# A change to a kernel

A Trainium2 kernel in raw Bass. Each change is traced through the code before it is run; then its result is given, and at the end why.

## The inputs

From the reference program:

~~~python
D_MODEL = 1024
BATCH = 1
SEQ = 2048
DEPTH = 1
DEC_BATCH = 8
DEC_SEQ = 4
PAST_LEN = 16384
PAGE_SIZE = 128
ML_HEADS = 4
ML_DK = D_MODEL // 8
ML_DV = D_MODEL // 8
ML_WIDTH = ML_HEADS * ML_DV
ML_CHUNK = 64
GATE_SOFTCAP = 15.0
SWA_HEADS = 8
SWA_KV_HEADS = 2
SWA_HD = D_MODEL // 16
SWA_GROUP = SWA_HEADS // SWA_KV_HEADS
SWA_WIDTH = SWA_HEADS * SWA_HD
WINDOW = 128
REL_BUCKETS = 32
REL_MAX_DIST = 128
MIX_WIDTH = ML_WIDTH + SWA_WIDTH
D_FF = -(-8 * D_MODEL // (3 * 256)) * 256
ALPHA = (2.0 * DEPTH) ** 0.25
BETA = (8.0 * DEPTH) ** -0.25
LN_EPS = 1e-5
NORM_EPS = 1e-6
NEG_INF = -1e30
IN_SIZES = (ML_HEADS * ML_DK, ML_HEADS * ML_DK, ML_WIDTH, ML_WIDTH, ML_HEADS, ML_HEADS,
            SWA_WIDTH, SWA_KV_HEADS * SWA_HD, SWA_KV_HEADS * SWA_HD)
VALUE_COL_GROUPS = (2, 8)
IN_COLS = sum(IN_SIZES)
kernel_name = "hymba_mlstm_swa_sink_step"
_drawn_inputs = setup_inputs
def setup_inputs(seed: int = 0) -> dict:
    key = jax.random.key(seed)
    ks = jax.random.split(key, 20)
    f32 = jnp.float32
    def nrm(k, shape, s):
        return jax.random.normal(k, shape, f32) * s
    wb = min(WINDOW, PAST_LEN)
    col_scale = jnp.concatenate([jnp.full((n,), BETA if i in VALUE_COL_GROUPS else 1.0, f32)
                                 for i, n in enumerate(IN_SIZES)])
    return {
        "x_prompt": nrm(ks[0], (BATCH, SEQ, D_MODEL), 1.0),
        "x_sample": nrm(ks[1], (DEC_BATCH, DEC_SEQ, D_MODEL), 1.0),
        "state_mlstm_C": nrm(ks[2], (DEPTH, DEC_BATCH, ML_HEADS, ML_DK, ML_DV), 0.05),
        "state_mlstm_n": nrm(ks[3], (DEPTH, DEC_BATCH, ML_HEADS, ML_DK), 0.1),
        "state_mlstm_m": nrm(ks[4], (DEPTH, DEC_BATCH, ML_HEADS), 1.0),
        "cache_swa_k": nrm(ks[5], (DEPTH, DEC_BATCH, wb, SWA_KV_HEADS, SWA_HD), 1.0),
        "cache_swa_v": nrm(ks[6], (DEPTH, DEC_BATCH, wb, SWA_KV_HEADS, SWA_HD), BETA),
        "w_in": nrm(ks[7], (DEPTH, D_MODEL, IN_COLS), D_MODEL ** -0.5) * col_scale,
        "b_igate": nrm(ks[8], (DEPTH, ML_HEADS), 0.1),
        "b_fgate": jnp.linspace(3.0, 6.0, ML_HEADS, dtype=f32)[None] + nrm(ks[9], (DEPTH, ML_HEADS), 0.1),
        "ml_norm_g": 1.0 + nrm(ks[10], (DEPTH, ML_WIDTH), 0.02),
        "swa_sinks": nrm(ks[11], (DEPTH, SWA_HEADS), 0.5),
        "rel_bias": nrm(ks[12], (REL_BUCKETS, SWA_HEADS), 0.1),
        "w_out": nrm(ks[13], (DEPTH, MIX_WIDTH, D_MODEL), BETA * MIX_WIDTH ** -0.5),
        "ln1_g": 1.0 + nrm(ks[14], (DEPTH, D_MODEL), 0.02),
        "ln1_b": nrm(ks[15], (DEPTH, D_MODEL), 0.02),
        "w_ffn_in": nrm(ks[16], (DEPTH, D_MODEL, 2 * D_FF), BETA * D_MODEL ** -0.5),
        "w_ffn_out": nrm(ks[17], (DEPTH, D_FF, D_MODEL), BETA * D_FF ** -0.5),
        "ln2_g": 1.0 + nrm(ks[18], (DEPTH, D_MODEL), 0.02),
        "ln2_b": nrm(ks[19], (DEPTH, D_MODEL), 0.02),
    }
def setup_inputs(seed=0):
    import zlib
    import numpy as np
    out = dict(_drawn_inputs(seed))
    spreads = {}
    factors = {'ml_norm_g': 24.666,
     'swa_sinks': 200.0,
     'rel_bias': 110.453,
     'ln1_g': 7.837,
     'ln1_b': 7.769,
     'ln2_g': 24.083,
     'ln2_b': 23.638}
    for name, (base, spread) in spreads.items():
        noise = np.random.default_rng([zlib.crc32(name.encode()), seed]).standard_normal(out[name].shape)
        drawn = base * np.exp(spread * noise) if base else spread * noise
        out[name] = jnp.asarray(drawn.astype(out[name].dtype))
    for name, factor in factors.items():
        out[name] = (out[name] * factor).astype(out[name].dtype)
    return out
~~~

## The kernel

This version passes the check below. Parts that the changes do not touch are left out, as marked.

~~~python
from contextlib import ExitStack
import numpy as np
import concourse.bass as bass
from concourse import mybir
F32 = mybir.dt.float32
F32R = mybir.dt.float32r
ALU = mybir.AluOpType
ACT = mybir.ActivationFunctionType
AX = mybir.AxisListType
P = 128
D = 1024
KD = D // P
SEQ = 2048
DB, DT = 8, 4
NS = DB * DT
NT = SEQ + NS
NG = 5
TG = NT // NG
TOK = 104
NTT = TG // TOK
H = 4
C = 128
# ... lines 23 to 26 left out
FF = 2816
KF = FF // P
HALF = KF // 2
NPROJ = 22
MQ, MK, MV, MO, SQ, SK, SV = 0, 4, 8, 12, 16, 20, 21
QD, KD_SWA = H * P, 64
ML_SCALE = float(P) ** -0.5
SWA_SCALE = 64.0 ** -0.5
ALPHA = 2.0 ** 0.25
LN_EPS = 1e-5
NORM_EPS = 1e-6
CAP = 15.0
NEG = -1e30
HJ = 384
assert NG * TG == NT and NTT * TOK == TG
class Steps:
    def __init__(self, eng, sem, turn=0, each=0):
        self.eng, self.sem, self.turn, self.each, self.k = eng, sem, turn, each, 0
    def __call__(self, ins):
        self.k += 1
        ins.then_inc(self.sem, 1)
        self.eng.wait_ge(self.sem, self.turn * self.each + self.k)
    def end(self):
        assert self.k == self.each, (self.sem, self.k)
class Store:
    def __init__(self, nc, ctx):
        self.nc, self.ctx = nc, ctx
    def sb(self, name, shape, dt=F32):
        return self.ctx.enter_context(self.nc.sbuf_tensor(name, shape, dt))
    def ps(self, name, shape):
        return self.ctx.enter_context(self.nc.psum_tensor(name, shape, F32))
    def sem(self, name):
        return self.nc.alloc_semaphore(name)
# ... lines 60 to 77 stand in the diff
        g_in = m.sem("p_g_in")
        g_hi = m.sem("p_g_hi")
        g_split = m.sem("p_g_split")
        raw_in = [m.sem(f"p_raw_in{s}") for s in range(2)]
        hi_done = [m.sem(f"p_hi{s}") for s in range(2)]
        lo_done = [m.sem(f"p_lo{s}") for s in range(2)]
        acc_full = m.sem("p_acc_full")
        acc_free = m.sem("p_acc_free")
# ... lines 86 to 112 stand in the diff
                    load(i, s)
                for s in range(2):
# ... lines 115 to 137 stand in the diff
                    act.wait_ge(g_in, 16)
# ... lines 139 to 147 stand in the diff
                    nc.gpsimd.tensor_tensor(wlo[:, s], raw[:, s], whi[:, s].bitcast(F32),
# ... lines 149 to 187 stand in the diff
                        n = s * NG + g
                        dve.wait_ge(acc_full, i * (2 * NG) + NG + n + 1)
                        nc.vector.tensor_copy(out[:, s, g * TG:(g + 1) * TG],
                                                     acc[(n + NG) % 2][:, 0:TG]).then_inc(acc_free, 1)
def gates(nc, io, keep):
    cols, bias, bias_prev, ident = keep["cols"], keep["bias"], keep["bias_prev"], keep["ident"]
    with ExitStack() as ctx:
        m = Store(nc, ctx)
        gi = m.sb("gi", [H, NT])
        gf = m.sb("gf", [H, NT])
        b = m.sb("b", [H, NT])
        run = m.sb("run", [H, NT])
        xs = m.sb("xs", [H, 2, NT])
        ue = m.sb("ue", [64, NT])
        start = m.sb("start", [H, SEQ])
        small = m.sb("small", [H, 32])
        m0 = m.sb("m0_sb", [H, DB])
        m_last = m.sb("m_last", [H, DB])
        mprev = m.sb("mprev", [H, NC])
        relb = m.sb("relb", [32, 8])
        onehot = m.sb("onehot", [32, HJ])
        outside = m.sb("outside", [8, HJ])
        ext = m.sb("ext_sb", [8, HJ])
        anti = m.sb("anti", [P, P])
        hank = m.sb("hank", [P, 8, 2 * W])
        srow = m.sb("srow", [32, 132])
        repl = m.sb("repl", [32, P])
        srow_all = m.sb("srow_all", [P, 132])
        smask = m.sb("smask", [P, 2, NS])
        ps = m.ps("ps", [P, 4, 512])
        pt = m.ps("pt", [P, 3, 512])
        loaded = m.sem("g_loaded")
        dve_s, act_s, pe_s, pool_s = m.sem("g_dve"), m.sem("g_act"), m.sem("g_pe"), m.sem("g_pool")
        stored = m.sem("g_stored")
        ext_out = m.sem("g_ext_out")
        ext_in = m.sem("g_ext_in")
# ... lines 224 to 227 left out
        def _(sp):
            for dst, src in ((relb[:], io["rel_bias"]), (onehot[:], io["c_onehot"]), (outside[:], io["c_outside"]),
                             (gi[:], io["gateT"][0:H]), (gf[:], io["gateT"][H:2 * H]),
# ... lines 231 to 237 left out
            sp.dma_start(hank[:], bass.AP(tensor=e, offset=0, ap=[[1, P], [HJ, 8], [1, 2 * W]])).then_inc(ext_in, 16)
            for g in range(2):
                for t in range(DT):
                    sp.dma_start(srow[g * 16 + t * J:g * 16 + t * J + J, :],
                                 bass.AP(tensor=e, offset=g * J * HJ + 127 - t, ap=[[HJ, J], [1, 132]])).then_inc(ext_in, 16)
            sp.wait_ge(act_s, SCALES)
            sp.dma_start(io["xsT"], xs[:]).then_inc(stored, 16)
# ... lines 245 to 255 left out
        def _(act):
# ... lines 257 to 266 left out
            a(nc.scalar.activation(xs[:, 1, 0:SEQ], xs[:, 1, 0:SEQ], ACT.Exp))
            a(nc.scalar.activation(xs[:, 1, SEQ:NT], xs[:, 1, SEQ:NT], ACT.Exp))
        @block.vector
        def _(dve):
# ... lines 271 to 273 left out
            v(nc.vector.tensor_copy(ext[:], ps[0:8, 0, 0:HJ]))
# ... lines 275 to 285 left out
            at = lambda r, t: r[:, SEQ + t:NT:DT]
# ... lines 287 to 295 left out
            v(nc.vector.tensor_tensor(xs[:, 0], b[:], run[:], ALU.subtract))
            v(nc.vector.tensor_copy(m_last[:], at(run, DT - 1)))
            v(nc.vector.tensor_copy(mprev[:, 1:NC], run[:, C - 1:SEQ - 1:C]))
            v(nc.vector.tensor_tensor(xs[:, 1, 0:SEQ].rearrange("h (c t) -> h c t", t=C),
                                      xs[:, 0, 0:SEQ].rearrange("h (c t) -> h c t", t=C),
                                      mprev[:].unsqueeze(2).broadcast_to([H, NC, C]), ALU.add))
            v(nc.vector.tensor_tensor(xs[:, 1, SEQ:NT].rearrange("h (c t) -> h c t", t=DT),
                                      xs[:, 0, SEQ:NT].rearrange("h (c t) -> h c t", t=DT),
                                      m0[:].unsqueeze(2).broadcast_to([H, DB, DT]), ALU.add))
            v(nc.vector.tensor_tensor(ue[0:H], gi[:], b[:], ALU.subtract))
# ... lines 306 to 312 left out
            for i in range(4):
                dve.wait_ge(pe_s, 5 + i)
                src = ps[:, i, :].rearrange("p (h k) -> p h k", k=2 * W)
# ... lines 316 to 322 left out
            for half in range(2):
                v(nc.vector.tensor_tensor(sb[:, half, P:].rearrange("p (b t) -> p b t", t=DT),
                                          smask[:, half].rearrange("p (b t) -> p b t", t=DT),
                                          srow_all[:, P:132].unsqueeze(1).broadcast_to([P, DB, DT]), ALU.add))
        @block.tensor
        def _(pe):
            q = lambda ins: ins.then_inc(pe_s, 1)
            pe.wait_ge(loaded, 16 * 11)
            q(pe.matmul(ps[0:8, 0, 0:HJ], relb[:], onehot[:], start=True, stop=True))
# ... lines 332 to 342 left out
            for i in range(4):
                q(pe.matmul(ps[:, i, :], anti[:], hank[:, 2 * i:2 * i + 2, :], start=True, stop=True))
            q(pe.matmul(pt[:, 0, 0:132], repl[:], srow[:], start=True, stop=True))
def prompt(nc, io, keep):
    cols, bias, bias_prev, ident = keep["cols"], keep["bias"], keep["bias_prev"], keep["ident"]
    with ExitStack() as ctx:
# ... lines 349 to 352 left out
        xs = m.sb("xs_b", [P, 2, H, 2, C])
# ... lines 354 to 384 left out
        m0, m3 = m.ps("m0b", [P, 512]), m.ps("m3b", [P, 512])
        m12 = m.ps("m12", [P, 2, 512])
        w01 = m.ps("w01", [P, 2, 512])
        w2, w3 = m.ps("w2b", [P, 512]), m.ps("w3b", [P, 512])
        heads_out = m12[:, :, 0:258].rearrange("p b (h e) -> p b h e", e=P + 1)
        const_in, zeroed, fence = m.sem("c_const"), m.sem("c_zeroed"), m.sem("c_fence")
        loaded = [m.sem(f"c_loaded{s}") for s in range(2)]
        names = ("k_turned v_turned scores sv_turned win out_ml state_up p_turned swa_out h_turned o_turned "
                 "e_ready qs_ready sv_ready nmx_ready p_ready kw_ready st_ready den_ready hn_ready ml_mixed "
                 "ow_ready msq_ready snk_arg sq_ready v_copied d_exp eo_ready p_exp pt_copied ssq_ready root_ready snk_exp "
                 "u_ready gate_sum gate_inv gate_ready bias_whole chunk_done").split()
        S = {n: m.sem("c_" + n) for n in names}
        each = dict.fromkeys(names, 1) | dict.fromkeys(("win", "p_turned", "nmx_ready", "p_exp", "pt_copied"), 4)
        dve_s = m.sem("c_dve")
        DVE_STEPS = 13
        AHEAD = 2
        mix_out = [m.sem(f"c_mix_out{s}") for s in range(2)]
        kv_out, st_out = m.sem("c_kv_out"), m.sem("c_st_out")
        def wait(eng, name, c, k=1):
            eng.wait_ge(S[name], c * each[name] + k + 1)
        block = ctx.enter_context(nc.Block())
        @block.sync
        def _(sp):
            def load(c, s):
                tok = bass.ds(c * C, C)
                sp.dma_start(inp[:, s], io["projT"][0:20, :, tok].rearrange("t p n -> p t n")).then_inc(loaded[s], 16)
                sp.dma_start(kwin[:, s], bass.AP(tensor=io["projT"].tensor, offset=SK * P * NT - W + c * C,
                                                 ap=[[NT, P], [1, 2 * W]])).then_inc(loaded[s], 16)
                sp.dma_start(svT[:, s], io["projT"][SV, :, tok]).then_inc(loaded[s], 16)
                sp.dma_start(xs[:, s].rearrange("p h w n -> p (h w) n"),
                             bass.AP(tensor=io["xsT"].tensor, offset=c * C, ap=[[0, P], [NT, 2 * H], [1, C]])).then_inc(loaded[s], 16)
            def store(c, s):
                sp.dma_start(io["mixT"][:, :, bass.ds(c * C, C)].rearrange("t p n -> p t n"), mix[:, s]).then_inc(mix_out[s], 16)
            for dst, src in ((causal[:], io["c_causal"]), (sinks[:], bass.AP(tensor=io["sinks"].tensor, offset=0, ap=[[0, P], [1, 8]])), (gml[:], io["g_ml"])):
                sp.dma_start(dst, src).then_inc(const_in, 16)
            for s in range(2):
                load(s, s)
            sp.dma_start(io["p_k"], io["projT"][SK, :, SEQ - W:SEQ]).then_inc(kv_out, 16)
            sp.dma_start(io["p_v"], io["projT"][SV, :, SEQ - W:SEQ]).then_inc(kv_out, 16)
            with sp.Fori(0, NC // 2 - 1) as i:
                for s in range(2):
# ... lines 426 to 428 left out
                    load(2 * i + 2 + s, s)
                    wait(sp, "chunk_done", 2 * i + s)
                    sp.wait_ge(const_in, 48)
                    store(2 * i + s, s)
            for s in range(2):
                wait(sp, "chunk_done", NC - 2 + s)
                store(NC - 2 + s, s)
# ... lines 436 to 443 left out
        def _(pool):
# ... lines 445 to 454 left out
            def chunk(i, s):
# ... lines 456 to 458 left out
                nc.gpsimd.tensor_tensor(expo[:], xs[:, s, :, 0], causal[:].unsqueeze(1).broadcast_to([P, H, C]),
                                        ALU.add).then_inc(S["e_ready"], 1)
                wait(pool, "out_ml", c, 0)
                nc.gpsimd.tensor_tensor(qs[:], inp[:, s, MQ:MQ + 4], xs[:, s, :, 1], ALU.mult).then_inc(S["qs_ready"], 1)
# ... lines 463 to 467 left out
            for s in range(2):
                chunk(0, s)
                if s == 0:
                    wait(pool, "nmx_ready", 0, 4)
                    nc.gpsimd.tensor_copy(bias[:, :, 0:W], bias_prev[:]).then_inc(S["bias_whole"], 1)
            with pool.Fori(1, NC // 2) as i:
# ... lines 474 to 476 left out
        def _(pe):
# ... lines 478 to 485 left out
            def turn_window(c, r, bank):
                wait(pe, "p_exp", c, r + 1)
                for g in range(2):
                    for half in range(2):
                        last = pe.transpose(bank[:, (2 * g + half) * W:(2 * g + half + 1) * W],
                                            pw[:, r % 2, g, half * W:half * W + W], ident[:])
                last.then_inc(S["p_turned"], 1)
            def window_values(c, s, r):
                wait(pe, "pt_copied", c, r + 1)
                for g in range(2):
                    for half in range(2):
                        last = pe.matmul(w3[:, r * P + g * 64:r * P + g * 64 + 64], ptw[:, r % 2, 2 * g + half],
                                         vs[:, s if half else 1 - s, g * 64:g * 64 + 64],
                                         start=(half == 0), stop=(half == 1))
# ... lines 500 to 504 left out
            def chunk(i, s, more):
# ... lines 506 to 540 left out
                if more:
# ... lines 542 to 547 left out
                if more:
# ... lines 549 to 562 left out
            with pe.Fori(0, NC // 2 - 1) as i:
# ... lines 564 to 568 left out
        def _(act):
# ... lines 570 to 576 left out
            def copy_turned(c, r):
                wait(act, "p_turned", c, r + 1)
                nc.scalar.activation(ptw[:, r % 2].rearrange("p a q -> p (a q)"), (m3 if r == 1 else w2)[:], ACT.Copy).then_inc(S["pt_copied"], 1)
            def scale_queries(s):
                nc.scalar.activation(sq8[:], inp[:, s, SQ:SQ + 4], ACT.Copy, scale=SWA_SCALE).then_inc(S["sq_ready"], 1)
            def chunk(i, s, more):
# ... lines 583 to 590 left out
                nc.scalar.activation(vaug[:, :, 0:P], m12[:, 0].rearrange("p (h e) -> p h e", e=P), ACT.Copy).then_inc(S["v_copied"], 1)
# ... lines 592 to 597 left out
                if more:
# ... lines 599 to 612 left out
                if more:
# ... lines 614 to 619 left out
            with act.Fori(0, NC // 2 - 1) as i:
# ... lines 621 to 625 left out
        def _(dve):
            def window_max(v, c, r, first=False):
                wait(dve, "win", c, 2 * (r // 2) + 2)
                if not first:
                    wait(dve, "p_exp", c, r - 1)
                dve.sem_inc(fence, 1)
                for g in range(2):
                    a, hd = 2 * r + g, g * J + r
                    last = nc.vector.tensor_tensor_reduce(
                        sw[:, r % 2, g], w01[:, g, (r % 2) * 256:(r % 2) * 256 + 256], bias[:, hd], 1.0,
                        sinks[:, a:a + 1], ALU.add, ALU.max, mx[:, a:a + 1])
                v(last)
                nc.vector.tensor_scalar(nmx[:, 2 * r:2 * r + 2], mx[:, 2 * r:2 * r + 2], -1.0, None,
                                        ALU.mult).then_inc(S["nmx_ready"], 1)
            def chunk(i, s, more):
# ... lines 641 to 643 left out
                emcol = cols[:, bass.ds(c, 1), 32:32 + H]
                sc_b = xs[:, s, :, 1]
                dve.wait_ge(loaded[s], i * 64 + 64)
                wait(dve, "d_exp", c, 0)
                nc.vector.tensor_copy(ucol[:, s].unsqueeze(1), cols[:, bass.ds(c, 1), 0:H]).then_inc(S["u_ready"], 1)
# ... lines 649 to 652 left out
                nc.vector.scalar_tensor_tensor(prob[:].rearrange("p h t -> p (h t)"), m12[:, 1], ML_SCALE,
                                               decay[:].rearrange("p h t -> p (h t)"), ALU.mult, ALU.mult).then_inc(S["p_ready"], 1)
                wait(dve, "k_turned", c)
                nc.vector.scalar_tensor_tensor(kw[:], m0[:].rearrange("p (h e) -> p h e", e=P), ML_SCALE,
                                               decay[:, :, C - 1:C].broadcast_to([P, H, P]), ALU.mult, ALU.mult).then_inc(S["kw_ready"], 1)
                window_max(v, c, 2)
                window_max(v, c, 3)
                wait(dve, "nmx_ready", c, 4)
                nc.vector.tensor_tensor(snk[:], sinks[:], nmx[:], ALU.add).then_inc(S["snk_arg"], 1)
                wait(dve, "gate_sum", c)
                nc.vector.reciprocal(gate[:], gate[:]).then_inc(S["gate_inv"], 1)
                wait(dve, "out_ml", c)
                nc.vector.tensor_copy(den[:].rearrange("p (b h) -> p b h", h=2).unsqueeze(3),
                                      heads_out[:, :, :, P:P + 1]).then_inc(S["den_ready"], 1)
                wait(dve, "state_up", c)
                for h in range(H):
                    last = nc.vector.scalar_tensor_tensor(state[:, h], state[:, h], sc_b[:, h, C - 1:C],
                                                          (m3, m0)[h // 2][:, (h % 2) * 129:(h % 2) * 129 + 129],
                                                          ALU.mult, ALU.add)
                last.then_inc(S["st_ready"], 1)
                wait(dve, "den_ready", c)
                v(nc.vector.scalar_tensor_tensor(rec[:], den[:], -1.0, den[:], ALU.mult, ALU.max))
                v(nc.vector.tensor_tensor(rec[:].unsqueeze(1), rec[:].unsqueeze(1), emcol, ALU.max))
                v(nc.vector.reciprocal(rec[:], rec[:]))
                wait(dve, "ssq_ready", c)
                v(nc.vector.tensor_tensor(root[:], ssq[:], rec[:], ALU.mult))
                v(nc.vector.tensor_tensor(root[:], root[:], rec[:], ALU.mult))
                nc.vector.tensor_scalar(root[:], root[:], 1.0 / P, NORM_EPS, ALU.mult, ALU.add).then_inc(S["msq_ready"], 1)
                wait(dve, "root_ready", c)
                v(nc.vector.reciprocal(root[:], root[:]))
                v(nc.vector.tensor_tensor(rec[:], rec[:], root[:], ALU.mult))
                nc.vector.tensor_tensor(hn[:].rearrange("p (b h) e -> p b h e", h=2), heads_out[:, :, :, 0:P],
                                        rec[:].rearrange("p (b h) -> p b h", h=2).unsqueeze(3).broadcast_to([P, 2, 2, P]),
# ... lines 686 to 700 stand in the diff
                nc.vector.tensor_tensor(mix[:, s, 0:4].rearrange("p h t -> p (h t)"), m3[:],
                                        gate[:].rearrange("p h t -> p (h t)"), ALU.mult).then_inc(S["ml_mixed"], 1)
# ... lines 703 to 708 stand in the diff
            dve.wait_ge(const_in, 48)
            dve.wait_ge(zeroed, 4)
            ahead = Steps(dve, dve_s)
            window_max(ahead, 0, 0, True)
            window_max(ahead, 0, 1, True)
            with dve.Fori(0, NC // 2 - 1) as i:
                for s in range(2):
                    chunk(i, s, True)
            for s in range(2):
                chunk(NC // 2 - 1, s, s == 0)
            dve.wait_ge(S["st_ready"], NC + 1)
            nc.vector.tensor_copy(nlast[:].unsqueeze(2), state[:, :, P:P + 1]).then_inc(dve_s, 1)
def sample(nc, io, keep):
    cols, ident, sbias = keep["cols"], keep["ident"], keep["sbias"]
    with ExitStack() as ctx:
        m = Store(nc, ctx)
        inp = m.sb("s_inp", [P, NPROJ, NS])
        xs = m.sb("s_xs", [P, H, 2, NS])
        state = m.sb("s_state", [P, DB * H, P + 1])
        n0 = m.sb("s_n0", [P, DB * H])
        kc = m.sb("s_kc", [P, DB, W])
        vc = m.sb("s_vc", [P, DB, P])
        causal = m.sb("s_causal", [NS, NS])
        sinkcol = m.sb("s_sinkcol", [P, 1])
        gml = m.sb("s_gml", [P, H])
        expo = m.sb("s_expo", [NS, H, NS])
        decay = m.sb("s_decay", [NS, H, NS])
        prob = m.sb("s_prob", [NS, H, NS])
        vaug = m.sb("s_vaug", [NS, H, P + 1])
        ktok = m.sb("s_ktok", [NS, H, P])
        kw = m.sb("s_kw", [NS, DB, H, P])
        qs = m.sb("s_qs", [P, H, DB * (NS + DT)])
# ... lines 741 to 751 left out
        kv = m.ps("s_kv", [P, 2, 512])
        upd = m.ps("s_upd", [P, 2, 512])
        ho = m.ps("s_ho", [P, 2, 512])
        sc = m.ps("s_sc", [P, 512])
        wi = m.ps("s_wi", [P, 512])
        heads_out = ho[0:NS, :, 0:258].rearrange("p b (h e) -> p b h e", e=P + 1)
        names = "loaded zeroed v_done a_done kv_turned scores win p_turned win_out heads up h_turned stored".split()
        S = {n: m.sem("s_" + n) for n in names}
        LOADS = 12
        block = ctx.enter_context(nc.Block())
        sig = {n: m.sem("s_v_" + n) for n in ("expo", "prob", "kw", "nmx", "snk", "wprob", "pt", "den", "msq", "hn", "state", "mixed", "tok", "qb", "qs")}
        @block.sync
        def _(sp):
            tok = slice(SEQ, NT)
            for dst, src in (
                    (inp[:], io["projT"][:, :, tok].rearrange("t p n -> p t n")),
                    (xs[:].rearrange("p h w n -> p (h w) n"),
                     bass.AP(tensor=io["xsT"].tensor, offset=SEQ, ap=[[0, P], [NT, 2 * H], [1, NS]])),
# ... lines 770 to 776 left out
            for i, a in enumerate("kv"):
# ... lines 778 to 790 left out
        def _(pe):
            pe.wait_ge(S["loaded"], 16 * LOADS)
            for i, a in enumerate((SK, SV)):
# ... lines 794 to 802 left out
            for b in range(DB):
                half, rows = b // 4, slice(32 * (b % 4), 32 * (b % 4) + 32)
                q = qb[:, b].rearrange("p g t j -> p (g t j)")
                pe.matmul(wi[rows, half * 160:half * 160 + W], q, kc[:, b], start=True, stop=True)
                last = pe.matmul(wi[rows, half * 160 + W:half * 160 + 160], q, inp[:, SK], start=True, stop=True)
# ... lines 808 to 817 left out
            for half in range(2):
                pe.transpose(wi[:, half * P:half * P + P], swin[:, half, 0:W], ident[:])
                last = pe.transpose(wi[0:NS, 256 + half * P:256 + half * P + P], swin[:, half, W:W + NS], ident[:])
# ... lines 821 to 830 left out
            for b in range(DB):
                half, c = b // 4, slice(32 * (b % 4), 32 * (b % 4) + 32)
                pe.matmul(sc[:, b * 32:b * 32 + 32], vc[:, b], pt1[:, half, c], start=True, stop=False)
                last = pe.matmul(sc[:, b * 32:b * 32 + 32], kvtok[:, 1], pt2[:, half, c], start=False, stop=True)
# ... lines 835 to 840 left out
        def _(act):
# ... lines 842 to 847 left out
            for half in range(2):
                a(nc.scalar.activation(swin[:, half], swin[:, half], ACT.Exp, bias=nmx[:, half:half + 1],
                                       accum_out=psums[:, half:half + 1]))
# ... lines 851 to 858 left out
        def _(dve):
# ... lines 860 to 867 left out
            for h in range(H):
                last = nc.vector.scalar_tensor_tensor(expo[:, h], xs[0:NS, h, 0], cols[0:NS, NC, h:h + 1], causal[:],
                                                      ALU.add, ALU.add)
            last.then_inc(sig["expo"], 1)
            for h in range(H):
                last = nc.vector.tensor_tensor(
                    qs[:, h].rearrange("p (b r) -> p b r", r=NS + DT)[:, :, 0:DT],
                    inp[:, MQ + h].rearrange("p (b t) -> p b t", t=DT), xs[:, h, 1].rearrange("p (b t) -> p b t", t=DT), ALU.mult)
# ... lines 876 to 899 left out
            for half in range(2):
                last = nc.vector.tensor_scalar(swin[:, half], swin[:, half], snk[:, half:half + 1], None, ALU.mult)
# ... lines 902 to 922 left out
            for b in range(DB):
                dve.wait_ge(S["up"], b + 1)
                for h in range(H):
                    last = nc.vector.scalar_tensor_tensor(
                        state[:, b * H + h], state[:, b * H + h], xs[:, h, 1, DT * b + DT - 1:DT * b + DT],
# ... lines 928 to 940 left out
def layer(nc, io):
    OUT1, IN, OUT2 = 8, 2 * KF, 16
    FIRST = OUT1 + IN
# ... lines 944 to 946 left out
    BANKS = 4
    NORMS = 2 * NTT
    with ExitStack() as ctx:
        m = Store(nc, ctx)
        raw = m.sb("l_raw", [P, 2, HALF, P])
        whi = m.sb("l_whi", [P, 2, HALF, P], F32R)
        wlo = m.sb("l_wlo", [P, 2, HALF, P], F32R)
        ah = m.sb("ah", [P, KD, TG], F32R)
        al = m.sb("al", [P, KD, TG], F32R)
        mixr = m.sb("mixr", [P, KD, TG])
        nxt = m.sb("nxt", [P, KD, TG])
        res = m.sb("res", [P, KD, TG])
        hh = m.sb("hh", [P, KF, TG], F32R)
        hl = m.sb("hl", [P, KF, TG], F32R)
        hbuf = m.sb("hbuf", [P, TG])
        silu = m.sb("silu", [P, 2, TG])
# ... lines 963 to 965 left out
        gb1 = m.sb("gb1", [P, 2, KD])
# ... lines 967 to 970 left out
        acc = m.ps("l_acc", [P, BANKS, 512])
        turned = m.ps("turned", [P, 2, 512])
        back = m.ps("back", [P, 2, 512])
        S = {n: m.sem("l_" + n) for n in
             "const_in mix_in x_in hi_done lo_done slab_done evac mix_split ta_full tb_full normed root_arg root_done "
             "x1_split silu_done h_hi h_split mix_hi y_ready moved".split()}
        raw_in = [m.sem(f"l_raw_in{s}") for s in range(2)]
        y_out = [m.sem(f"l_y_out{s}") for s in range(2)]
        dve_s = m.sem("l_dve")
        fences = m.sem("l_fences")
# ... lines 981 to 986 left out
        def _(sp):
            def slab8(i, s):
                sp.dma_start(raw[:, s, 0:KD], io["wB"][bass.ds(i, 1)].rearrange("a p k n -> (a p) k n")).then_inc(raw_in[s], 16)
            def slab11(i, s):
                sp.dma_start(raw[:, s], io["w2"][bass.ds(i, 1)].rearrange("a p k n -> (a p) k n")).then_inc(raw_in[s], 16)
            def stream(base, lo, hi, load, off):
                with sp.Fori(lo, hi) as u:
                    for s in range(2):
                        sp.wait_ge(S["lo_done"], base + 2 * u + s - 1)
                        apart(sp)
                        load(2 * u + s + off, s)
            def mixed(g):
                sp.dma_start(mixr[:], io["mixT"][:, :, bass.ds(g * TG, TG)].rearrange("t p n -> p t n")).then_inc(S["mix_in"], 16)
            def tokens(g):
                sp.dma_start(nxt[:], io["xT"][bass.ds(g, 1)].rearrange("a p k n -> (a p) k n")).then_inc(S["x_in"], 16)
# ... lines 1002 to 1005 left out
            row = lambda a: bass.AP(tensor=io[a].tensor, offset=0, ap=[[0, TOK], [1, D]])
# ... lines 1007 to 1009 left out
            with sp.Fori(0, NG - 1) as g:
                at = g * SLABS + FIRST
# ... lines 1012 to 1021 left out
            stream((NG - 1) * SLABS + FIRST, 0, 8, slab11, 0)
        @block.gpsimd
        def _(pool):
            def rest(base, lo, hi, k):
                with pool.Fori(lo, hi) as u:
                    for s in range(2):
                        pool.wait_ge(S["hi_done"], base + 2 * u + s + 1)
                        nc.gpsimd.tensor_tensor(wlo[:, s, 0:k], raw[:, s, 0:k], whi[:, s, 0:k].bitcast(F32), ALU.subtract).then_inc(S["lo_done"], 1)
            rest(0, 0, FIRST // 2, KD)
            with pool.Fori(0, NG - 1) as g:
                at = g * SLABS + FIRST
                rest(at, 0, HEAD, HALF)
                rest(at + 2 * HEAD, 0, OUT1 // 2, KD)
                rest(at + OUT1, HEAD, 8, HALF)
                rest(at + OUT1 + OUT2, 0, KF, KD)
            rest((NG - 1) * SLABS + FIRST, 0, 8, HALF)
        @block.scalar
        def _(act):
            def rounded(n, k):
                for s in range(2):
                    act.wait_ge(raw_in[s], n // 2 * 16 + 16 if isinstance(n, int) else n * 8 + 16)
                    act.wait_ge(S["slab_done"], n + s + 1)
                    act.wait_ge(S["const_in"], CONSTS)
                    nc.scalar.activation(whi[:, s, 0:k], raw[:, s, 0:k], ACT.Copy).then_inc(S["hi_done"], 1)
# ... lines 1046 to 1049 left out
            def store(g, i):
                act.wait_ge(S["y_ready"], g * NTT + i + 1)
                act.dma_start(io["y"][bass.ds(g * TG + i * TOK, TOK), :], nrm[:, i % 2]).then_inc(y_out[i % 2], 16)
            def gated(g, base, j, s):
# ... lines 1054 to 1056 left out
                nc.scalar.activation(silu[:, s], acc[:, 2 * s, 0:TG], ACT.Silu).then_inc(S["silu_done"], 1)
            def pairs(g, base, lo, hi, last):
                with act.Fori(lo // 2, hi // 2 - last) as q:
                    for s in range(2):
                        rounded(base + 4 * q + 2 * s + 2, KD)
                        gated(g, base, 2 * q + s, s)
                if last:
                    rounded(base + 2 * hi - 2, KD)
                    gated(g, base, hi - 2, 0)
                    rounded(base + 2 * hi, HALF)
                    gated(g, base, hi - 1, 1)
            for s in range(2):
                act.sem_inc(y_out[s], 16)
            for s in range(2):
                act.wait_ge(raw_in[s], 16)
                nc.scalar.activation(whi[:, s, 0:KD], raw[:, s, 0:KD], ACT.Copy).then_inc(S["hi_done"], 1)
            with act.Fori(1, 5) as u:
                rounded(u * 2, KD)
# ... lines 1075 to 1077 left out
            with act.Fori(0, NG - 1) as g:
                at = g * SLABS + FIRST
                norm = g * NORMS + NTT
                rounded(at + 2, HALF)
                rounded(at + 4, KD)
                with act.Fori(1, OUT1 // 2) as u:
                    rounded(at + 4 + 2 * u, KD)
                rounded(at + OUT1 + 2 * HEAD, HALF)
                for t in range(HEAD, 8):
                    rounded(at + OUT1 + 2 * t + 2, HALF if t < 7 else KD)
                    if t < HEAD + NTT:
                        root(norm + t - HEAD)
                for i in range(NTT):
                    rounded(at + OUT1 + OUT2 + 2 * i + 2, KD)
                    gated(g + 1, at + OUT1 + OUT2, i, i % 2)
                    root(norm + NTT + i)
                    store(g, i)
                pairs(g + 1, at + OUT1 + OUT2, NTT, KF, 1)
            at = (NG - 1) * SLABS + FIRST
            with act.Fori(1, 8) as u:
                rounded(at + 2 * u, HALF)
            for i in range(NTT):
                root((NG - 1) * NORMS + NTT + i)
                store(NG - 1, i)
            for s in range(2):
                act.wait_ge(y_out[s], 16 + 16 * NG * NTT // 2)
        @block.tensor
        def _(pe):
            def slab(n, s, bank, hx, lx, k0, k, total):
                pe.wait_ge(S["lo_done"], n + 1)
                for c in range(k):
                    a = k0 + c
                    pe.matmul(acc[:, bank, 0:TG], whi[:, s, c], hx[:, a], start=(a == 0), stop=False)
                    pe.matmul(acc[:, bank, 0:TG], whi[:, s, c], lx[:, a], start=False, stop=False)
                    last = pe.matmul(acc[:, bank, 0:TG], wlo[:, s, c], hx[:, a], start=False, stop=(a == total - 1))
                last.then_inc(S["slab_done"], 1)
            def tile(n, m, b):
                pe.wait_ge(S["evac"], m + 1)
                slab(n, b % 2, b, ah, al, 0, KD, KD)
# ... lines 1117 to 1120 left out
            def turn(src, i):
                for k in range(KD):
# ... lines 1123 to 1125 left out
            def turn_back(g, i):
                pe.wait_ge(S["x1_split"], g * NTT + i + 1)
                for k in range(KD):
# ... lines 1129 to 1134 left out
            with pe.Fori(0, OUT1 // BANKS) as q:
# ... lines 1136 to 1145 left out
            with pe.Fori(0, IN // BANKS) as q:
                for b in range(BANKS):
                    tile(q * BANKS + b + OUT1, q * BANKS + b + OUT1, b)
            with pe.Fori(0, NG - 1) as g:
                at = g * SLABS + FIRST
                ta = g * TILES + FIRST
# ... lines 1152 to 1179 left out
                with pe.Fori(NTT // 2, KF // 2) as q:
                    for b in range(BANKS):
                        tile(ai + q * BANKS + b, ti + q * BANKS + b, b)
            at, ta = (NG - 1) * SLABS + FIRST, (NG - 1) * TILES + FIRST
            pe.wait_ge(S["h_split"], NG * KF + 2)
            with pe.Fori(0, 2) as q:
# ... lines 1186 to 1188 left out
            for i in range(NTT):
                pe.wait_ge(S["normed"], (NG - 1) * NORMS + NTT + i)
                turn(res, i)
        @block.vector
        def _(dve):
# ... lines 1194 to 1196 left out
            def split_mix(turn):
                nc.vector.tensor_copy(ah[:], mixr[:]).then_inc(S["mix_hi"], 1)
                dve.wait_ge(S["mix_hi"], turn + 1)
                nc.vector.tensor_tensor(al[:], mixr[:], ah[:].bitcast(F32), ALU.subtract).then_inc(S["mix_split"], 1)
            def add(dst, t, bank, slab):
                dve.wait_ge(S["slab_done"], slab + 3)
                nc.vector.scalar_tensor_tensor(dst[:, t], dst[:, t], ALPHA, acc[:, bank, 0:TG], ALU.mult, ALU.add).then_inc(S["evac"], 1)
            def normed(v, n, g, i, second):
# ... lines 1205 to 1214 left out
                nc.vector.tensor_scalar(nrm[:, i % 2], turned_tok, mv[:, 0:1], rstd[:, 1:2],
                                        ALU.subtract, ALU.mult).then_inc(S["normed"], 1)
            def split(v, g, i):
# ... lines 1218 to 1224 left out
                v(nc.vector.tensor_tensor(nxt[:, :, t], nxt[:, :, t], gb1[:, 1].unsqueeze(2).broadcast_to([P, KD, TOK]), ALU.add))
                v(nc.vector.tensor_copy(ah[:, :, t], nxt[:, :, t]))
                nc.vector.tensor_tensor(al[:, :, t], nxt[:, :, t], ah[:, :, t].bitcast(F32), ALU.subtract).then_inc(S["x1_split"], 1)
# ... lines 1228 to 1231 left out
            def gated(g, base, tiles, j, s):
# ... lines 1233 to 1235 left out
                nc.vector.tensor_tensor(hbuf[:], silu[:, s], acc[:, 2 * s + 1, 0:TG], ALU.mult).then_inc(S["evac"], 2)
                dve.wait_ge(S["evac"], tiles + 2 * j + 2 + BANKS)
                at = bass.ds(j, 1)
                nc.vector.tensor_copy(hh[:, at], hbuf[:].unsqueeze(1)).then_inc(S["h_hi"], 1)
                dve.wait_ge(S["h_hi"], g * KF + j + 1)
                nc.vector.tensor_tensor(hl[:, at], hbuf[:].unsqueeze(1), hh[:, at].bitcast(F32), ALU.subtract).then_inc(S["h_split"], 1)
# ... lines 1242 to 1244 left out
            dve.wait_ge(S["x_in"], 16)
# ... lines 1246 to 1255 left out
            with dve.Fori(0, KF // 2) as q:
# ... lines 1257 to 1259 left out
            with dve.Fori(0, NG - 1) as g:
                at = g * SLABS + FIRST
                ta = g * TILES + FIRST
# ... lines 1263 to 1270 left out
                dve.wait_ge(S["x_in"], g * 16 + 32)
# ... lines 1272 to 1287 left out
                with dve.Fori(NTT // 2, KF // 2) as q:
# ... lines 1289 to 1291 left out
            at = (NG - 1) * SLABS + FIRST
            for t in range(8):
                add(res, t, t % BANKS, at + 2 * t + 1)
            v = Steps(dve, dve_s, NG - 1, v.each)
            v.k = before
            for i in range(NTT):
                normed(v, (NG - 1) * NORMS + NTT + i, NG - 1, i, True)
                output(v, (NG - 1) * NORMS + NTT + i, i)
def bass_hymba_step(nc, io):
    io["projT"] = nc.dram_tensor("projT", [NPROJ, P, NT], F32, kind="Internal").ap()
    io["gateT"] = nc.dram_tensor("gateT", [8, NT], F32, kind="Internal").ap()
    io["xsT"] = nc.dram_tensor("xsT", [H, 2, NT], F32, kind="Internal").ap()
    io["ext"] = nc.dram_tensor("ext", [8, HJ], F32, kind="Internal").ap()
    io["mixT"] = nc.dram_tensor("mixT", [8, P, NT], F32, kind="Internal").ap()
    project(nc, io)
    with ExitStack() as ctx:
        m = Store(nc, ctx)
        keep = {
# ... lines 1310 to 1314 left out
            "ident_in": m.sem("ident_in"),
# ... lines 1316 to 1325 left out
def constants():
# ... lines 1327 to 1335 left out
    smask = np.stack([np.where(half * 4 + row[:, None] // 32 == seq, 0.0, NEG) for half in range(2)], 1)
    s, t = np.arange(C)[:, None], np.arange(C)
    ds, dt = np.arange(NS)[:, None], np.arange(NS)
    return {
# ... lines 1340 to 1344 left out
        "c_causal_s": np.where((ds <= dt) & (ds // DT == dt // DT), 0.0, NEG),
# ... lines 1346 to 1350 left out
def layout(a):
# ... lines 1352 to 1356 left out
    out = {
        "xT": np.ascontiguousarray(x.reshape(NG, TG, KD, P).transpose(0, 3, 2, 1)),
        "wA": slabs(w[:, cols], KD),
        "wG": np.ascontiguousarray(w[:, gates].reshape(KD, P, 8).transpose(1, 0, 2)),
    }
    swa = [512 + (g * J + j) * 64 + d for j in range(J) for g in range(2) for d in range(64)]
    w1 = slabs(f("w_ffn_in")[0], KD)
    out.update({
        "wB": np.concatenate([slabs(f("w_out")[0][[*range(512), *swa]], KD), w1.reshape(2, KF, P, KD, P).swapaxes(0, 1).reshape(2 * KF, P, KD, P)]),
        "w2": f("w_ffn_out")[0].reshape(2, HALF, P, KD, P).transpose(3, 0, 2, 1, 4).reshape(2 * KD, P, HALF, P),
        "g1": f("ln1_g").reshape(KD, P).T, "b1": f("ln1_b").reshape(KD, P).T, "g2": f("ln2_g"), "b2": f("ln2_b"),
# ... lines 1368 to 1386 left out
OUTS = {
    "y": [NT, D],
# ... lines 1389 to 1391 left out
def kernel(**inputs):
# ... lines 1393 to 1396 left out
    io = {n: nc.dram_tensor("in_" + n, a.shape, F32, kind="ExternalInput").ap() for n, a in arrays.items()}
# ... lines 1398 to 1403 left out
    return (
        one(o["y"][0:SEQ]), np.ascontiguousarray(o["y"][SEQ:NT]).reshape(DB, DT, D),
# ... lines 1406 to 1409 left out
~~~

## The check

Each version is built for the chip and then run in the instruction-level simulator with its race detector on. The run must end, and the outputs must be finite and agree with the reference within bounds. A version can fail by a data race, a semaphore race, a deadlock, NaN or inf, wrong values, a read of memory that it has not written, or a refusal by the build. The simulator fills memory that was never written with NaN and refuses most reads of bytes that still belong to an earlier tile. The race detector takes semaphore waits and drains, with what follows from them, as order. Queue order serves between TensorE's matmuls and transposes, except in the row-tile case below; on another engine it does not order a compute instruction's write after an earlier compute instruction's read, whatever the distance. It also counts as data races, when nothing orders them, two engines on one PSUM bank and 32-partition quadrant, reads included; two matmuls from different row tiles of one tiling mode into one bank and quadrant; and two Pool instructions in which different Q7 cores both read or both write the same 16 partitions, the cores being counted from each operand's start partition. A wait on an engine's compute instruction covers its earlier compute instructions. Most reads of SBUF or PSUM bytes last written under another tensor's name are refused, padding included.

## Change 1, to the kernel above

~~~diff
--- before.py
+++ after.py
@@ -60,18 +60,20 @@
 def project(nc, io):
     with ExitStack() as ctx:
         m = Store(nc, ctx)
+        XK, XR = KD // 2, 3
         xh = m.sb("xh", [P, KD, NT], F32R)
         xl = m.sb("xl", [P, KD, NT], F32R)
-        xraw = m.sb("xraw", [P, KD, TG])
+        xraw = m.sb("xraw", [P, XR, XK, TG])
+        graw = m.sb("graw", [P, KD, P])
         raw = m.sb("raw", [P, 2, KD, P])
         whi = m.sb("whi", [P, 2, KD, P], F32R)
         wlo = m.sb("wlo", [P, 2, KD, P], F32R)
         ghi = m.sb("ghi", [P, KD, P], F32R)
         glo = m.sb("glo", [P, KD, P], F32R)
         out = m.sb("out", [P, 2, NT])
-        grow = m.sb("grow", [8, NT])
-        acc = [m.ps(f"acc{i}", [P, 512]) for i in range(2)]
-        x_in = m.sem("p_x_in")
+        grow = m.sb("grow", [8, 2, TG])
+        acc = [m.ps(f"acc{i}", [P, 512]) for i in range(8)]
+        x_in = [m.sem(f"p_x_in{r}") for r in range(XR)]
         x_hi = m.sem("p_x_hi")
         x_split = m.sem("p_x_split")
         g_zero = m.sem("p_g_zero")
@@ -86,27 +88,44 @@
         out_free = [m.sem(f"p_out_free{s}") for s in range(2)]
         g_stored = m.sem("p_g_stored")
         ITER = NPROJ // 2
+        FIRST = 3 * NG
         block = ctx.enter_context(nc.Block())
+        def half(t, h):
+            return t[:, h % 2 * XK:h % 2 * XK + XK, h // 2 * TG:h // 2 * TG + TG]
         @block.sync
         def _(sp):
             def load(i, s):
                 sp.dma_start(raw[:, s], io["wA"][bass.ds(i * 2 + s, 1)].rearrange("a p k n -> (a p) k n")).then_inc(raw_in[s], 16)
-            def store(i, s):
-                sp.wait_ge(acc_free, (i * 2 + s + 2) * NG)
+            def load_x(h):
+                sp.dma_start(xraw[:, h % XR], io["xT"][h // 2, :, h % 2 * XK:h % 2 * XK + XK]).then_inc(x_in[h % XR], 16)
+            def store(i, s, tiles=None):
+                sp.wait_ge(acc_free, tiles or (i * 2 + s + 2) * NG)
                 sp.wait_ge(g_in, 16)
                 sp.dma_start(io["projT"][bass.ds(i * 2 + s, 1)].rearrange("a p n -> (a p) n"),
                              out[:, s]).then_inc(out_free[s], 16)
+            def store_gates(g):
+                sp.wait_ge(acc_free, 3 * g + 1)
+                sp.dma_start(io["gateT"][:, g * TG:g * TG + TG], grow[:, g % 2]).then_inc(g_stored, 16)
+            load_x(0)
             sp.wait_ge(g_zero, 1)
-            sp.dma_start(raw[:, 0, :, 0:8], io["wG"]).then_inc(g_in, 16)
-            sp.dma_start(xraw[:], io["xT"][0]).then_inc(x_in, 16)
-            sp.wait_ge(g_split, 1)
+            sp.dma_start(graw[:, :, 0:8], io["wG"]).then_inc(g_in, 16)
+            load_x(1)
             for s in range(2):
                 load(0, s)
-            with sp.Fori(1, NG) as g:
-                sp.wait_ge(x_split, g)
-                sp.wait_ge(g_in, 16)
-                sp.dma_start(xraw[:], io["xT"][bass.ds(g, 1)].rearrange("a p k n -> (a p) k n")).then_inc(x_in, 16)
-            with sp.Fori(1, ITER) as i:
+            load_x(2)
+            for h in range(XR, 2 * NG):
+                sp.wait_ge(x_split, h - XR + 1)
+                load_x(h)
+                if h >= 5 and h % 2:
+                    store_gates((h - 5) // 2)
+            for s in range(2):
+                sp.wait_ge(lo_done[s], 1)
+                load(1, s)
+            for g in range(NG - 2, NG):
+                store_gates(g)
+            for s in range(2):
+                store(0, s, FIRST)
+            with sp.Fori(2, ITER) as i:
                 for s in range(2):
                     sp.wait_ge(lo_done[s], i)
                     sp.wait_ge(g_in, 16)
@@ -115,23 +134,28 @@
                     store(i - 1, s)
             for s in range(2):
                 store(ITER - 1, s)
-            sp.wait_ge(acc_free, NG)
-            sp.dma_start(io["gateT"], grow[:]).then_inc(g_stored, 16)
-            sp.wait_ge(g_stored, 16)
+            sp.wait_ge(g_stored, 16 * NG)
             for s in range(2):
                 sp.wait_ge(out_free[s], 16 * (ITER + 1))
         @block.scalar
         def _(act):
+            def round_x(h):
+                act.wait_ge(x_in[h % XR], h // XR * 16 + 16)
+                nc.scalar.activation(half(xh, h), xraw[:, h % XR], ACT.Copy).then_inc(x_hi, 1)
+            round_x(0)
             act.wait_ge(g_in, 16)
-            nc.scalar.activation(ghi[:], raw[:, 0], ACT.Copy).then_inc(g_hi, 1)
-            with act.Fori(0, NG) as g:
-                act.wait_ge(x_in, g * 16 + 16)
-                act.wait_ge(g_in, 16)
-                nc.scalar.activation(xh[:, :, bass.ds(g * TG, TG)], xraw[:], ACT.Copy).then_inc(x_hi, 1)
+            nc.scalar.activation(ghi[:], graw[:], ACT.Copy).then_inc(g_hi, 1)
+            round_x(1)
             for s in range(2):
                 act.wait_ge(raw_in[s], 16)
                 nc.scalar.activation(whi[:, s], raw[:, s], ACT.Copy).then_inc(hi_done[s], 1)
-            with act.Fori(1, ITER) as i:
+            for h in range(2, 2 * NG):
+                round_x(h)
+            for s in range(2):
+                act.wait_ge(raw_in[s], 32)
+                act.wait_ge(acc_full, FIRST - 1 + s)
+                nc.scalar.activation(whi[:, s], raw[:, s], ACT.Copy).then_inc(hi_done[s], 1)
+            with act.Fori(2, ITER) as i:
                 for s in range(2):
                     act.wait_ge(raw_in[s], i * 16 + 16)
                     act.wait_ge(acc_full, (i * 2 + s) * NG)
@@ -139,9 +163,9 @@
                     nc.scalar.activation(whi[:, s], raw[:, s], ACT.Copy).then_inc(hi_done[s], 1)
         @block.gpsimd
         def _(pool):
-            nc.gpsimd.memset(raw[:, 0], 0.0).then_inc(g_zero, 1)
+            nc.gpsimd.memset(graw[:], 0.0).then_inc(g_zero, 1)
             pool.wait_ge(g_hi, 1)
-            nc.gpsimd.tensor_tensor(glo[:], raw[:, 0], ghi[:].bitcast(F32), ALU.subtract).then_inc(g_split, 1)
+            nc.gpsimd.tensor_tensor(glo[:], graw[:], ghi[:].bitcast(F32), ALU.subtract).then_inc(g_split, 1)
             with pool.Fori(0, ITER) as i:
                 for s in range(2):
                     pool.wait_ge(hi_done[s], i + 1)
@@ -149,39 +173,55 @@
                                             ALU.subtract).then_inc(lo_done[s], 1)
         @block.tensor
         def _(pe):
-            def product(bank, hi, lo, g):
+            def product(bank, hi, lo, g, halves=False):
                 for k in range(KD):
+                    if halves and k % XK == 0:
+                        pe.wait_ge(x_split, 2 * g + k // XK + 1)
                     xs = slice(g * TG, (g + 1) * TG)
                     pe.matmul(acc[bank][:, 0:TG], hi[:, k], xh[:, k, xs], start=(k == 0), stop=False)
                     pe.matmul(acc[bank][:, 0:TG], hi[:, k], xl[:, k, xs], start=False, stop=False)
                     last = pe.matmul(acc[bank][:, 0:TG], lo[:, k], xh[:, k, xs], start=False, stop=(k == KD - 1))
-                return last
+                last.then_inc(acc_full, 1)
             pe.wait_ge(g_split, 1)
             for g in range(NG):
-                pe.wait_ge(x_split, g + 1)
-                if g >= 2:
-                    pe.wait_ge(acc_free, g - 1)
-                product(g % 2, ghi, glo, g).then_inc(acc_full, 1)
-            with pe.Fori(0, ITER) as i:
+                for j, (hi, lo) in enumerate(((ghi, glo), *((whi[:, s], wlo[:, s]) for s in range(2)))):
+                    t = 3 * g + j
+                    if g == 0 and j:
+                        pe.wait_ge(lo_done[j - 1], 1)
+                    if t >= 6:
+                        pe.wait_ge(acc_free, t - 5)
+                    product(2 + t % 6, hi, lo, g, halves=(j == 0))
+            with pe.Fori(1, ITER) as i:
                 for s in range(2):
                     pe.wait_ge(lo_done[s], i + 1)
                     for g in range(NG):
                         n = s * NG + g
                         pe.wait_ge(acc_free, i * (2 * NG) + NG + n - 1)
-                        product((n + NG) % 2, whi[:, s], wlo[:, s], g).then_inc(acc_full, 1)
+                        product((n + NG) % 2, whi[:, s], wlo[:, s], g)
         @block.vector
         def _(dve):
+            def split_x(h):
+                dve.wait_ge(x_hi, h + 1)
+                nc.vector.tensor_tensor(half(xl, h), xraw[:, h % XR], half(xh, h).bitcast(F32),
+                                        ALU.subtract).then_inc(x_split, 1)
             for s in range(2):
                 dve.sem_inc(out_free[s], 16)
-            with dve.Fori(0, NG) as g:
-                dve.wait_ge(x_hi, g + 1)
-                xs = bass.ds(g * TG, TG)
-                nc.vector.tensor_tensor(xl[:, :, xs], xraw[:], xh[:, :, xs].bitcast(F32),
-                                        ALU.subtract).then_inc(x_split, 1)
+            split_x(0)
+            split_x(1)
             for g in range(NG):
-                dve.wait_ge(acc_full, g + 1)
-                nc.vector.tensor_copy(grow[:, g * TG:(g + 1) * TG], acc[g % 2][0:8, 0:TG]).then_inc(acc_free, 1)
-            with dve.Fori(0, ITER) as i:
+                if g < NG - 1:
+                    split_x(2 * g + 2)
+                    split_x(2 * g + 3)
+                for j in range(3):
+                    t = 3 * g + j
+                    if j == 0 and g >= 2:
+                        dve.wait_ge(g_stored, 16 * (g - 1))
+                    dve.wait_ge(acc_full, t + 1)
+                    if j == 0:
+                        nc.vector.tensor_copy(grow[:, g % 2], acc[2 + t % 6][0:8, 0:TG]).then_inc(acc_free, 1)
+                    else:
+                        nc.vector.tensor_copy(out[:, j - 1, g * TG:(g + 1) * TG], acc[2 + t % 6][:, 0:TG]).then_inc(acc_free, 1)
+            with dve.Fori(1, ITER) as i:
                 for s in range(2):
                     dve.wait_ge(out_free[s], i * 16 + 16)
                     for g in range(NG):
@@ -686,15 +726,14 @@
                                         ALU.mult).then_inc(S["hn_ready"], 1)
                 wait(dve, "snk_exp", c)
                 wait(dve, "p_exp", c, 4)
-                if more:
-                    wait(dve, "bias_whole", 0)
-                    window_max(v, c + 1, 0)
-                    window_max(v, c + 1, 1)
                 v(nc.vector.tensor_tensor(snk[:], snk[:], psums[:, s], ALU.add))
                 v(nc.vector.reciprocal(snk[:], snk[:]))
                 wait(dve, "swa_out", c)
                 nc.vector.tensor_tensor(ow[:].rearrange("p r (g d) -> p (r g) d", g=2), w3[:].rearrange("p (a d) -> p a d", d=64),
                                         snk[:].unsqueeze(2).broadcast_to([P, 8, 64]), ALU.mult).then_inc(S["ow_ready"], 1)
+                if more:
+                    wait(dve, "bias_whole", 0)
+                    window_max(v, c + 1, 0)
                 dve.wait_ge(mix_out[s], i * 16 + 16)
                 wait(dve, "h_turned", c)
                 wait(dve, "gate_ready", c)
@@ -703,6 +742,7 @@
                 wait(dve, "o_turned", c)
                 nc.vector.tensor_copy(mix[:, s, 4:8].rearrange("p h t -> p (h t)"), w2[:]).then_inc(S["chunk_done"], 1)
                 if more:
+                    window_max(v, c + 1, 1)
                     assert v.k == DVE_STEPS + AHEAD, v.k
                 else:
                     dve.sem_inc(dve_s, AHEAD)
~~~

### Trace

1. Hunks in order.
- Allocation: `xraw` becomes `[P, 3, 4, TG]`, `graw` is new, `grow` becomes `[8, 2, TG]`, `acc` grows from 2 to 8 banks, and `x_in` becomes three semaphores.
- Sync: half-group x loads, per-group `store_gates` on the one `g_stored`, peeled `load(1, s)` and `store(0, s, FIRST)`, and a loop from 2.
- Scalar: `round_x` per half, peeled rounding for i=1, and a loop from 2.
- Pool: gate weights use `graw`.
- Tensor: 15 peeled products on banks 2 to 7, with a loop from 1.
- Vector: `split_x`, 15 peeled evacuations, and a wait on `g_stored`.
- Prompt: two `window_max` calls move later in the chunk.

2. Does it fit? With TG=416 and NT=2080, bytes per partition are: `xh`+`xl` 133120, `xraw` 3·4·416·4=19968, `graw` 4096, `raw`+`whi`+`wlo` 24576, `ghi`+`glo` 8192, `out` 16640 and `grow` 3328. The sum is 209920. The Trainium skill's SBUF page gives about 208 KiB usable, so about 2,900 remain; `keep` is entered after `project`. Eight `[P, 512]` fp32 tensors are exactly eight banks.

3. x ring. Can `load_x(h)` overwrite a slot still being read? For h=3, `sp.wait_ge(x_split, h - XR + 1)` asks 1, so split 0 is done, and split 0 waited `x_hi` 1. For h=9 it asks 7, so split 6 is done. `x_in[r]` is awaited at 16, 32, 48 and, for slot 0 at h=9, 64. Each later load on a slot follows the split that follows its wait, so increments of one slot never mix.

4. Gate weights. `memset(graw[:])` increments `g_zero`, and the DMA into columns 0:8 follows it. ACT waits `g_in` 16, and Pool waits `g_hi`. All of `graw` is written before `ghi` reads it. `raw` is now first written by `load(0, s)` and is complete for each slot.

5. PE. At t=0 it waits `g_split`, then `x_split` 1 and 2. At t=1 and t=2 it waits `lo_done[0]` and `lo_done[1]` at 1. At t=6, bank 2, `acc_free` 1 covers t=0; at t=14, bank 4, `acc_free` 9 covers t=8. At i=1, n=0 the bank is 1, unused before; n=1 uses bank 0; n=2 returns to bank 1 with `acc_free` 10+5+2-1=16, which covers product index 15. Evacuation bank `(n + NG) % 2` matches.

6. Weight slots. ACT rewrites `whi[:, 0]` for i=1 after `acc_full` 14, and t=13 is its last reader; `whi[:, 1]` waits 15, after t=14. Pool's subtract follows `hi_done` 2. `load(1, s)` follows `lo_done[s]` 1. At i=2, s=0 the ACT wait is 20 = 15+5. These counts agree.

7. `out`. `store(0, s, FIRST)` waits 15 evacuations. DVE at i=1 waits `out_free[s]` 32, which is the initial 16 plus that store. `store(1, 0)` waits (2+0+2)·5=20, right.

8. Can sync and DVE block each other? At h=5 sync has issued x 5 before it waits `acc_free` 1. DVE needs only splits 0 to 3 for that. At h=7 it waits `acc_free` 4, after x 7; DVE needs splits 4 and 5. At h=9 it waits 7, after x 9; DVE needs splits 6 and 7, and `g_stored` 16 from a store already issued at h=5. For g=3 and g=4 the stores needed are numbers 1 and 2, both issued. No cycle appears.

9. `grow` reuse. DVE at g=2 runs `dve.wait_ge(g_stored, 16 * (g - 1))`, that is 16, then overwrites `grow[:, 0]`, which `store_gates(0)` reads. Is only that store able to supply the 16? `store_gates(1)` waits only `acc_free` 4, met by DVE's t=3 copy, which precedes the g=2 wait in DVE's program. Between the two stores sync waits `x_split` 4 and 5 and `acc_free` 4, and never `g_stored`. So both DMAs may be in flight, adding to the same semaphore, while DVE waits for 16.

10. Does queue order rescue step 9? The Trainium skill's DMA page says completion is not FIFO per issuing engine and warns that two DMAs in flight sharing one semaphore can satisfy an intermediate wait early. It also says HWDGE with k below 16 posts 16-k immediately. These stores have 8 partitions outermost on both sides, so k can be 8: two issued stores could give 8+8=16 before data is read. The wait at 16 can therefore be met by increments of different stores.

11. The same holds further on: g=3 waits 32 while stores 1 and 2 may be outstanding (`store_gates(2)` needs `acc_free` 7, from t=6, before the g=3 wait), and g=4 waits 48 against store 3, issued at `acc_free` 10. Nothing orders store g completing before store g+1 issues. The consequence is also an unordered write of `grow` against a DMA read. The final wait of 80 is a full total and is sound.

12. Prompt. `window_max(v, c + 1, 0)` now follows `ow_ready`. Its `wait(dve, "p_exp", c, r - 1)` gives 4(c+1). The r=1 call waits 4(c+1)+1 and now stands after `chunk_done`. `v` is still called 13 times, so the assert holds. `mx` and `nmx` are rewritten later than before, after `snk` is consumed.

13. Could the move deadlock? `ow_ready` needs `swa_out` of c, which needs all of c's `pt_copied`. If ACT performs its first exponent of c+1 before a copy of c, it would wait for ever. ACT lines 599 to 612 and PE lines 506 to 547 are left out, so this stays open and is not a finding.

14. Weighing. The peeled products, x ring and weight slots close on counts. The shared `g_stored`, awaited at intermediate totals with a second store unordered against the wait, is met early in `project`, before anything in `prompt`. It is first a semaphore whose threshold different increments can meet; the race on `grow` follows from it. The forecast is a semaphore race on `g_stored`, with some doubt over whether the detector counts same-queue DMAs as such.

Verdict before the run: it fails with a semaphore race (chance of passing: 25 in 100).

### Result

The version failed with a semaphore race.

~~~text
SemaphoreRace: DVE (I-934) waits for semaphore $119 p_g_stored >= 16, which can be met by SP (I-66) (incremented it to 16) and also by SP (I-72) (incremented it to 32): on hardware the wait may pass after either.
~~~

## Trying a fix

Steps 9 to 11 hold: the DVE wait at 16 on p_g_stored ($119) can be met by SP I-66 or I-72, two `store_gates` DMAs in flight together. A repair must order each store's increments after the earlier ones; waiting in `store_gates` serves every threshold without another semaphore.

~~~diff
--- before.py
+++ after.py
@@ -106,4 +106,6 @@
             def store_gates(g):
                 sp.wait_ge(acc_free, 3 * g + 1)
+                if g:
+                    sp.wait_ge(g_stored, 16 * g)
                 sp.dma_start(io["gateT"][:, g * TG:g * TG + TG], grow[:, g % 2]).then_inc(g_stored, 16)
             load_x(0)
~~~

Store g now issues only after 16·g, the full total of stores 0 to g-1, so the DVE waits at 16, 32 and 48 each name completed stores and `grow` is free. Each new wait needs only stores already issued, so it adds no cycle, and no space or semaphore is used. The remaining risk is the moved `window_max` calls: a left-out ACT or PE order in `prompt` may deadlock behind `ow_ready` or `chunk_done`. Chance of passing: 70 in 100.

The patched version passed the check.

The run confirms that `sp.wait_ge(g_stored, 16 * g)` removes the race and that the moved `window_max` calls do not deadlock in the simulator; the patched version was not run on a chip. The patch cures the fault. It gives up the overlap of a store with the next one, and sync's later `load_x(8)` now stands behind that wait too. For store 4 the order is more than the intermediate waits need. The try's "A repair must order each store's increments after the earlier ones" is too strict: an increment that a wait does not count is also safe when it is ordered after that wait. Store 4 is such a case: it needs `acc_free` 13, which comes from a copy behind the DVE's wait for 48.

## Why change 1 failed

The rule comes from the message: a wait for a count is unsafe when different increments can meet it. The Trainium skill's DMA page gives the mechanism, two DMAs in flight filling one semaphore together. Before the change every group had its own columns of `grow`, and one store at the end was awaited at its full 16. On a chip the copy could overwrite `grow[:, 0]` under the DMA and spoil `gateT` (not run).

The trace in hindsight. The forecast was right. Steps 9 and 10 decided it, and both hold. Recounted, the 209920 bytes, the `x_in` totals up to 64, `acc_free` 9 for t = 14 and 16 for n = 2, and the store waits of 1, 4, 7, 10 and 13 all agree. Step 13 rested on left-out lines; the patched version keeps the moved `window_max` calls, so that order does not deadlock in the simulator. The overwrite of `grow` named in steps 9 to 11 goes away once each store waits for the full total of the earlier ones.

To carry over. When one final store is split into several through a two-slot buffer, check for each intermediate wait whether a later DMA on the same semaphore can be issued before that wait passes. Such a DMA is safe if it is issued after the wait, or after the full total of the stores that the wait counts. A semaphore per slot also serves, where that slot's next store depends on work after the wait.
